# A change to a kernel

A Trainium2 kernel in raw Bass. Each change is traced through the code before it is run; then its result is given, and at the end why.

## The inputs

From the reference program:

~~~python
D_MODEL = 1024
BATCH = 1
SEQ = 256
DEPTH = 2
D_FF = 2816
D_MIX = D_MODEL
POOL_CH = D_MIX // 2
POOL_WINDOWS = (2, 4, 8, 16)
POOL_GROUPS = len(POOL_WINDOWS)
POOL_GC = POOL_CH // POOL_GROUPS
CONV_CH = D_MIX - POOL_CH
CONV_WIDTH = 31
AB_IN = POOL_CH + 2 * CONV_CH
SGU_CH = D_MIX
SGU_HEADS = 8
SGU_HC = SGU_CH // SGU_HEADS
CHUNK = 128
N_EVEN = (DEPTH + 1) // 2
N_ODD = DEPTH // 2
EPS = 1e-6
kernel_name = "hybrid_pool_conv_sgu_macaron"
_drawn_inputs = setup_inputs
def setup_inputs(seed: int = 0) -> dict:
    key = jax.random.key(seed)
    ks = iter(jax.random.split(key, 32))
    def nrm(shape, scale):
        return jax.random.normal(next(ks), shape, jnp.float32) * scale
    def gain(shape):
        return 1.0 + nrm(shape, 0.05)
    return {
        "x": nrm((BATCH, SEQ, D_MODEL), 1.0),
        "ffn1_norm": gain((DEPTH, D_MODEL)),
        "ffn1_w_in": nrm((DEPTH, D_MODEL, 2 * D_FF), D_MODEL ** -0.5),
        "ffn1_w_out": nrm((DEPTH, D_FF, D_MODEL), D_FF ** -0.5),
        "mix_norm": gain((DEPTH, D_MODEL)),
        "ffn2_norm": gain((DEPTH, D_MODEL)),
        "ffn2_w_in": nrm((DEPTH, D_MODEL, 2 * D_FF), D_MODEL ** -0.5),
        "ffn2_w_out": nrm((DEPTH, D_FF, D_MODEL), D_FF ** -0.5),
        "ab_w_in": nrm((N_EVEN, D_MODEL, AB_IN), D_MODEL ** -0.5),
        "pool_w": nrm((N_EVEN, POOL_GROUPS, POOL_GC, POOL_GC), POOL_GC ** -0.5),
        "pool_b": nrm((N_EVEN, POOL_GROUPS, POOL_GC), 0.02),
        "pool_scale": 0.5 + nrm((N_EVEN, POOL_CH), 0.05),
        "conv_w": nrm((N_EVEN, CONV_WIDTH, CONV_CH), CONV_WIDTH ** -0.5),
        "conv_b": nrm((N_EVEN, CONV_CH), 0.02),
        "conv_ln_g": gain((N_EVEN, CONV_CH)),
        "conv_ln_b": nrm((N_EVEN, CONV_CH), 0.02),
        "ab_w_out": nrm((N_EVEN, D_MIX, D_MODEL), D_MIX ** -0.5),
        "sgu_w_in": nrm((N_ODD, D_MODEL, 2 * SGU_CH), D_MODEL ** -0.5),
        "sgu_ln_g": gain((N_ODD, SGU_CH)),
        "sgu_ln_b": nrm((N_ODD, SGU_CH), 0.02),
        "sgu_w": nrm((N_ODD, SGU_HEADS, CHUNK, CHUNK), CHUNK ** -0.5),
        "sgu_b": 1.0 + nrm((N_ODD, SGU_HEADS, CHUNK), 0.05),
        "sgu_w_out": nrm((N_ODD, SGU_CH, D_MODEL), SGU_CH ** -0.5),
        "final_norm": gain((D_MODEL,)),
    }
def setup_inputs(seed=0):
    import zlib
    import numpy as np
    out = dict(_drawn_inputs(seed))
    spreads = {}
    factors = {'pool_b': 7.805,
     'conv_b': 3.172,
     'conv_ln_b': 6.462,
     'sgu_ln_g': 3.727,
     'sgu_ln_b': 8.0,
     'sgu_b': 3.485}
    for name, (base, spread) in spreads.items():
        noise = np.random.default_rng([zlib.crc32(name.encode()), seed]).standard_normal(out[name].shape)
        drawn = base * np.exp(spread * noise) if base else spread * noise
        out[name] = __import__('jax').numpy.asarray(drawn.astype(out[name].dtype))
    for name, factor in factors.items():
        out[name] = (out[name] * factor).astype(out[name].dtype)
    return out
~~~

## The kernel

This version passes the check below. Parts that the changes do not touch are left out, as marked.

~~~python
from contextlib import ExitStack
import concourse.bass as bass
from concourse import mybir
ALU = mybir.AluOpType
ACT = mybir.ActivationFunctionType
F32 = mybir.dt.float32
F32R = mybir.dt.float32r
I32 = mybir.dt.int32
P = 128
EPS = 1e-6
POOL_WINDOWS = (2, 4, 8, 16)
# ... lines 12 to 17 stand in the diff
    return count if i is None else i * per + count
def hybrid_trunk(nc, x, ffn1_norm, ffn1_w_in, ffn1_w_out, mix_norm, ffn2_norm, ffn2_w_in, ffn2_w_out,
                 ab_w_in, pool_w, pool_b, pool_scale, conv_w, conv_b, conv_ln_g, conv_ln_b, ab_w_out,
                 sgu_w_in, sgu_ln_g, sgu_ln_b, sgu_w, sgu_b, sgu_w_out, final_norm, out):
    _, T, D = x.shape
    TT = T // P
    KD = D // P
    FF = ffn1_w_out.shape[1]
    STEPS = FF // WIDTH
    POOL_CH = pool_scale.shape[1]
    CONV_CH = conv_b.shape[1]
    TAPS = conv_w.shape[1]
    CT = CONV_CH // P
# ... lines 31 to 36 left out
    stages = [("ffn", ffn1_w_in[0], ffn1_w_out[0], ffn1_norm[0]), ("mix0", None, None, mix_norm[0]),
              ("ffn", ffn2_w_in[0], ffn2_w_out[0], ffn2_norm[0]),
              ("ffn", ffn1_w_in[1], ffn1_w_out[1], ffn1_norm[1]), ("mix1", None, None, mix_norm[1]),
              ("ffn", ffn2_w_in[1], ffn2_w_out[1], ffn2_norm[1])]
# ... lines 41 to 56 stand in the diff
        if kind == "mix0":
            order += [("pooled", 0), ("pooled", 1), ("pool", 0), ("pool", 1), "var", "spread"]
        if kind == "mix1":
            order += [("spatial_w", 0), ("spatial_w", 1)] + [("spatial", j) for j in range(4)]
    small = {name: n for n, name in enumerate(order)}
    with ExitStack() as ctx:
        def sb(name, shape, dt=F32):
            return ctx.enter_context(nc.sbuf_tensor(name, shape, dt))
        def sem(name):
            return ctx.enter_context(nc.semaphore(name))
        raw = sb("raw", [P, RAW, SLAB])
        w_hi = sb("w_hi", [P, RING, SLAB], F32R)
        w_lo = sb("w_lo", [P, RING, SLAB], F32R)
        xres = sb("xres", [P, TT, D])
        xs = sb("xs", [P, TT, D])
        xn_hi = sb("xn_hi", [P, KD, T], F32R)
        xn_lo = sb("xn_lo", [P, KD, T], F32R)
        act_hi = sb("act_hi", [P, KD, T], F32R)
        act_lo = sb("act_lo", [P, KD, T], F32R)
        sgh = sb("sgh", [P, 2, 2, T])
        gain = sb("gain", [P, 2, D])
        scratch = sb("scratch", [P, 6144])
        ident = sb("ident", [P, P])
# ... lines 80 to 85 left out
        cnt_i = sb("cnt_i", [P, 16], I32)
        share = sb("share", [P, G, 16])
        pool_bias = sb("pool_bias", [P, G])
# ... lines 89 to 100 stand in the diff
        LEAD = TAPS - 1
        o = 0
# ... lines 103 to 110 left out
        conv_in = space(CT * (LEAD + T)).rearrange("p (c t) -> p c t", c=CT)
# ... lines 112 to 121 left out
        DIAGS = 2 * D // P
# ... lines 123 to 136 left out
        raw_landed = [sem(f"raw_landed{i}") for i in range(RAW)]
        hi_half = sem("hi_half")
        lo_half = sem("lo_half")
        hi_split = sem("hi_split")
# ... lines 141 to 146 stand in the diff
        h_done = sem("h_done")
        consts = sem("consts")
# ... lines 149 to 156 left out
        small_full = sem("small_full")
        small_free = sem("small_free")
# ... lines 159 to 180 left out
        scaled = [sem(f"scaled{h}") for h in range(2)]
        out_landed = sem("out_landed")
# ... lines 183 to 193 stand in the diff
                if k == 3:
                    sp.wait_ge(slab_used, base[2])
                sp.dma_start(gain[:, k % 2, :], gains[k].rearrange("(a d) -> a d", a=1).broadcast_to([P, D]))\
                    .then_inc(gain_landed[k % 2], 16)
            def in_view(w):
# ... lines 199 to 222 stand in the diff
                        sp.dma_start(tap_rows, conv_w[0]).then_inc(mix0_landed, 16)
                        rows = [pool_b[0], pool_scale[0].rearrange("(c p) -> c p", p=P),
# ... lines 225 to 227 left out
                        for r, src in enumerate(rows):
                            sp.dma_start(col_rows[r * CT:(r + 1) * CT, :], src).then_inc(mix0_landed, 16)
                    with sp.Fori(1, (STEPS - 3) // 2) as i:
                        turn(i, i)
                    if k == 2:
                        sp.wait_ge(slab_used, base[2])
# ... lines 234 to 237 left out
                        sp.dma_start(scratch[:, 4096:4096 + HEADS * P],
                                     sgu_b[0].rearrange("(a h) s -> a (h s)", a=1).broadcast_to([P, HEADS * P]))\
# ... lines 240 to 268 stand in the diff
                    sp.wait_ge(scaled[h], t + 1)
                    sp.dma_start(out[0, t * P:(t + 1) * P, h * HALF:(h + 1) * HALF],
                                 xs[:, t, h * HALF:(h + 1) * HALF]).then_inc(out_landed, 16)
            sp.wait_ge(out_landed, 16 * 2 * TT)
        @block.gpsimd
        def _(pool):
            pool.memset(minus_half[:, :], -0.5).then_inc(consts, 1)
            pool.memset(ident[:, :], 0.0).then_inc(consts, 1)
# ... lines 277 to 315 left out
            for k in range(len(stages) + 1):
# ... lines 317 to 320 left out
                kind = stages[k][0] if k < len(stages) else None
# ... lines 322 to 328 left out
                    root(0, TT)
        @block.scalar
# ... lines 331 to 337 stand in the diff
                if n == 0:
                    o = SLAB // 2
                    act.activation(w_hi[:, 0, 0:o], raw[:, 0, 0:o], ACT.Copy).then_inc(hi_half, 1)
                act.activation(w_hi[:, n % RING, o:], raw[:, n % RAW, o:], ACT.Copy).then_inc(hi_split, 1)
            def split_to(n):
                nonlocal nxt
                while nxt <= min(n, TOTAL - 1):
                    split(nxt)
                    nxt += 1
            def norm(k, t):
# ... lines 348 to 374 left out
            def gate(n, f, func, i=None, per=2):
                act.wait_ge(slab_used, at(n + 1, RING, i))
# ... lines 377 to 418 stand in the diff
                    act.wait_ge(consts, CONSTS)
                    act.activation(conv_in[:, 0:2, LEAD:], tp[n % 2][:, :].rearrange("p (j t) -> p j t", j=2),
                                   ACT.Copy).then_inc(small_free, 1)
                    split_to(b + 5)
                    def build_taps(lo, hi):
                        for m in range(lo, hi):
# ... lines 425 to 427 left out
                            act.activation(tap_diag(m), ident[:, :], ACT.Copy, scale=taps[:, c, q:q + 1])\
                                .then_inc(tap_built, 1)
                    gate(b + 2, f + 1, ACT.Sigmoid)
# ... lines 431 to 441 stand in the diff
                        n = small[("pooled", j)]
                        act.wait_ge(small_full, n + 1)
                        act.activation(pooled[:, 2 * j:2 * j + 2, :],
                                       tp[n % 2][:, :].rearrange("p (g t) -> p g t", g=2), ACT.Copy)\
                            .then_inc(small_free, 1)
                    build_taps(TAPS, TAPS + 8)
                    for j in range(2):
                        n = small[("pool", j)]
                        act.wait_ge(small_full, n + 1)
# ... lines 451 to 468 left out
                    for c in range(CT):
                        if c < 2:
                            act.wait_ge(yn_ready, 1)
                        else:
                            act.wait_ge(small_free, small["spread"] + 1)
                        act.activation(sq[:, c, :], y[:, c, :], ACT.Silu, bias=cols[:, 4, c:c + 1],
                                       scale=cols[:, 3, c:c + 1]).then_inc(post_ready, 1)
                        if c % 2:
                            act.wait_ge(post_ready, c + 1)
                            act.activation(act_hi[:, 3 + c:5 + c, :], sq[:, c - 1:c + 1, :], ACT.Copy)\
# ... lines 479 to 491 stand in the diff
                        act.wait_ge(slab_used, b + 5 + j)
                        act.activation(uT[:, 2 * j:2 * j + 2, :], bank[:, :, :], ACT.Gelu).then_inc(free, 1)
                        split_to(b + (10, 11, 11, 12)[j])
# ... lines 495 to 503 left out
        def _(dve):
# ... lines 505 to 518 left out
            def split_to(n):
                nonlocal nxt
                while nxt <= min(n, TOTAL - 1):
                    split(nxt)
                    nxt += 1
            def own(instruction):
                nonlocal steps
                steps += 1
                instruction.then_inc(dve_step, 1)
                return steps
# ... lines 529 to 560 left out
            def final(t):
# ... lines 562 to 564 left out
                for h in range(2):
# ... lines 566 to 571 left out
                    dve.scalar_tensor_tensor(out=xh, in0=acc[t][h][:, :], scalar=0.5, in1=xh,
                                             op0=ALU.mult, op1=ALU.add).then_inc(x_ready, 1)
# ... lines 574 to 580 left out
                root_wait(dve.tensor_scalar(ms_eps[:, t:t + 1], ms[:, t, 0:1], ms[:, t, 1:2], EPS,
                                            ALU.add, ALU.add))
# ... lines 583 to 598 stand in the diff
                dve.wait_ge(consts, CONSTS - 1)
                for g, w in enumerate(POOL_WINDOWS):
# ... lines 601 to 606 left out
            for k, (kind, *_) in enumerate(stages):
                b, f, e = base[k], fill0[k], ffn0[k]
                norm(k, 0)
                split_to(b)
                norm(k, 1)
# ... lines 612 to 642 stand in the diff
                        n = small["taps"]
                        dve.wait_ge(small_full, n + 1)
                        dve.tensor_copy(taps[:, :, :],
                                        tp[n % 2][:, 0:CT * TAPS].rearrange("p (c k) -> p c k", c=CT))\
                            .then_inc(small_free, 1)
                        n = small["columns"]
                        dve.wait_ge(small_full, n + 1)
                        dve.tensor_copy(cols[:, :, :], tp[n % 2][:, 0:5 * CT].rearrange("p (r c) -> p r c", c=CT))\
                            .then_inc(small_free, 1)
                        dve.wait_ge(small_free, n + 1)
# ... lines 653 to 659 stand in the diff
                    last = {}
                    def tap(c):
# ... lines 662 to 674 left out
                    dve.wait_ge(small_free, small[("hidden", k)] + 1)
# ... lines 676 to 682 stand in the diff
                        for c in (0, 2, 1) if q - 5 < TAPS - SHARED else (0, 1):
# ... lines 684 to 713 left out
                    dve.wait_ge(small_full, n + 1)
# ... lines 715 to 718 left out
                    for j in range(2):
                        dve.wait_ge(mix_hi, j + 3)
                        dve.tensor_tensor(act_lo[:, 4 + 2 * j:6 + 2 * j, :], sq[:, 2 * j:2 * j + 2, :],
                                          act_hi[:, 4 + 2 * j:6 + 2 * j, :].bitcast(F32), ALU.subtract)\
# ... lines 723 to 734 stand in the diff
                    dve.wait_ge(dve_step, s)
# ... lines 736 to 740 left out
                    for t in range(TT):
                        dve.wait_ge(dve_step, s - 1 + t)
                        dve.scalar_tensor_tensor(out=xs[:, t, :], in0=xs[:, t, :], scalar=rstd[:, t:t + 1],
                                                 in1=ln_b, op0=ALU.mult, op1=ALU.add).then_inc(v_ready, 1)
# ... lines 745 to 773 left out
        def _(pe):
            def three(dst, s_hi, s_lo, m_hi, m_lo, start, stop):
                pe.matmul(dst, s_hi, m_hi, start=start, stop=False)
                pe.matmul(dst, s_hi, m_lo, start=False, stop=False)
                return pe.matmul(dst, s_lo, m_hi, start=False, stop=stop)
            def slab_ready(n, i=None):
                pe.wait_ge(lo_split, at(n + 1, RING, i))
            def slab_in(n, bank, between=None):
                for j in range(2):
                    if between is not None and j == 1:
                        between()
                    for c in range(KD):
                        o = c * WIDTH + j * P
# ... lines 787 to 803 stand in the diff
                tok = slice(t * P, (t + 1) * P)
                for c in range(2):
                    if between is not None and c == 1:
                        between()
                    for h in range(2):
                        o = slice(c * D + h * HALF, c * D + (h + 1) * HALF)
                        mm = three(acc[t][h][:, :], act_hi[:, tile + c, tok], act_lo[:, tile + c, tok],
# ... lines 811 to 814 left out
            def small_bank(name):
                n = small[name]
                if n >= 2:
                    pe.wait_ge(small_free, n - 1)
                return tp[n % 2]
            def transposes(k, t, halves=(0, 1)):
                for h in halves:
                    bank = small_bank(("norm", k, t, h))
                    pe.wait_ge(xs_ready, 4 * k + 2 * t + h + 1)
                    for c in range(4):
# ... lines 825 to 850 stand in the diff
                for j in range(2):
                    for t in range(TT):
                        o = j * T + t * P
                        mm = pe.transpose(bank[:, o:o + P], sgh[:, 1, t, j * P:(j + 1) * P], ident[:, :])
                mm.then_inc(small_full, 1)
            def open_bank(n, which, f, i=None, per=2):
                bank, free = ((ga, ga_free), (ub, ub_free))[which]
                slab_ready(n, i)
                pe.wait_ge(free, at(f, per, i))
# ... lines 860 to 869 stand in the diff
                        between = half = None
                        if last and t == TT - 1:
                            if k + 1 < len(stages):
                                between = lambda: transposes(k + 1, 0)
                            else:
                                half = half_out
                        mm = slab_out(n, t, tile, start == n, last, between, half)
                        if t == TT - 1:
                            mm.then_inc(slab_used, 1)
                    if t == 0:
                        mm.then_inc(first_out, 1)
# ... lines 881 to 887 left out
            warm_up(WARM_UP)
# ... lines 889 to 919 stand in the diff
                        for c in range(CT):
                            mm = pe.transpose(bank[:, c * TAPS:(c + 1) * TAPS], tap_rows[:, c * P:(c + 1) * P],
                                              ident[0:TAPS, 0:TAPS])
                        mm.then_inc(small_full, 1)
# ... lines 924 to 939 stand in the diff
                            pe.wait_ge(tap_built, m + 1)
                            pe.matmul(ga[:, 0, :] if c == CT - 1 else ub[:, 1, :], tap_diag(m),
                                      conv_in[:, c, q:q + T], start=m in (0, TAPS),
                                      stop=q == TAPS - 1).then_inc(tap_used, 1)
                    pe.wait_ge(ub_free, f + 2)
                    pe.wait_ge(ga_free, f + 3)
                    convolve(0, DIAGS)
                    pe.wait_ge(window_done, 2)
                    pe.wait_ge(ub_free, f + 3)
                    for j in range(2):
                        bank = small_bank(("pooled", j))
# ... lines 951 to 976 left out
                    bank = small_bank("var")
                    for t in range(TT):
                        for c in range(CT):
                            if t == 0 and c % 2 == 0:
                                pe.wait_ge(sq_ready, c // 2 + 1)
                            mm = pe.matmul(bank[:, t:t + 1], sq[:, c, t * P:(t + 1) * P], avg[:, 0:1],
                                           start=c == 0, stop=c == CT - 1)
                    mm.then_inc(small_full, 1)
                    def spread():
                        bank = small_bank("spread")
                        pe.wait_ge(diag_ready, TT)
                        pe.matmul(bank[:, 0:T], ones[:, :], diag, start=True, stop=True).then_inc(small_full, 1)
                    slab_ready(b + 7)
                    pe.wait_ge(mix_ready, 2)
                    slab_out(b + 7, 0, 2, False, False, spread)
# ... lines 992 to 1005 stand in the diff
                        bank = small_bank(("spatial_w", j))
                        pe.wait_ge(mask_ready, 1)
                        for a in range(4):
                            mm = pe.transpose(bank[:, a * P:(a + 1) * P], spatial_w[:, 4 * j + a, :], ident[:, :])
                        mm.then_inc(small_full, 1)
                    full_in(b + 6, 0, f + 3)
                    def spatial(j):
                        bank = small_bank(("spatial", j))
                        pe.wait_ge(small_free, small[("spatial_w", 1)] + 1)
# ... lines 1015 to 1032 left out
def kernel(**inputs):
# ... lines 1034 to 1039 left out
    for name in _INS:
        a = _np.ascontiguousarray(inputs[name])
        arrays[f"in_{name}_dram"] = a
        args.append(nc.dram_tensor(f"in_{name}_dram", a.shape, _mybir.dt.from_np(a.dtype), kind="ExternalInput").ap())
    for i, (shape, dtype) in enumerate(_OUTS):
        dt = _mybir.dt.from_np(_np.dtype(dtype))
        args.append(nc.dram_tensor(f"out_{i}_dram", shape, dt, kind="ExternalOutput").ap())
# ... lines 1047 to 1050 left out
~~~

## The check

Each version is built for the chip and then run in the instruction-level simulator with its race detector on. The run must end, and the outputs must be finite and agree with the reference within bounds. A version can fail by a data race, a semaphore race, a deadlock, NaN or inf, wrong values, a read of memory that it has not written, or a refusal by the build. The simulator fills memory that was never written with NaN and refuses most reads of bytes that still belong to an earlier tile.

## Change 1, to the kernel above

~~~diff
--- before.py
+++ after.py
@@ -12,6 +12,7 @@
 WARM_UP = 14
 SLAB = 2048
 WIDTH = 256
+WIDE = 512
 RAW = 3
 RING = 6
 def at(count, per, i):
@@ -41,16 +42,20 @@
     gains = [s[3] for s in stages] + [final_norm]
     slabs_of = {"ffn": FFN_SLABS, "mix0": MIX0_SLABS, "mix1": MIX1_SLABS}
     banks_of = {"ffn": STEPS, "mix0": 4, "mix1": 4}
-    base, fill0, ffn0 = [0], [0], [0]
+    units_of = {"ffn": STEPS, "mix0": 2, "mix1": 2}
+    gated_of = {"ffn": 2 * STEPS, "mix0": 2, "mix1": 0}
+    base, fill0, ffn0, unit0, gated0 = [0], [0], [0], [0], [0]
     for kind, *_ in stages:
         base.append(base[-1] + slabs_of[kind])
         fill0.append(fill0[-1] + banks_of[kind])
         ffn0.append(ffn0[-1] + (STEPS if kind == "ffn" else 0))
+        unit0.append(unit0[-1] + units_of[kind])
+        gated0.append(gated0[-1] + gated_of[kind])
     TOTAL = base[-1]
     order = []
     for k, (kind, *_) in enumerate(stages):
         order += [("norm", k, t, h) for t in range(TT) for h in range(2)]
-        if kind != "mix1":
+        if kind == "mix0":
             order += [("hidden", k)]
         if k == 0:
             order += ["taps", "columns"]
@@ -89,12 +94,13 @@
         warm = sb("warm", [P, 1])
         taps = sb("taps", [P, CT, TAPS])
         cols = sb("cols", [P, 5, CT])
-        stats = sb("stats", [P, TT, 4, 6])
+        stats = sb("stats", [P, TT, 2, 6])
         mv = sb("mv", [P, TT, 2])
         ROOTS = 2 * (len(stages) + 1) + 2
         CONSTS = 11
         ga = ctx.enter_context(nc.psum_tensor("ga", [P, 2, T], F32))
         ub = ctx.enter_context(nc.psum_tensor("ub", [P, 2, T], F32))
+        row = [b[:, :, :].rearrange("p a b -> p (a b)") for b in (ga, ub)]
         acc = [[ctx.enter_context(nc.psum_tensor(f"acc{t}{h}", [P, HALF], F32)) for h in range(2)]
                for t in range(TT)]
         tp = [ctx.enter_context(nc.psum_tensor(f"tp{b}", [P, 512], F32)) for b in range(2)]
@@ -141,6 +147,9 @@
         lo_split = sem("lo_split")
         slab_used = sem("slab_used")
         first_out = sem("first_out")
+        first_rows = sem("first_rows")
+        gated = sem("gated")
+        hidden_full = sem("hidden_full")
         ga_free = sem("ga_free")
         ub_free = sem("ub_free")
         h_hi_done = sem("h_hi_done")
@@ -183,11 +192,27 @@
         block = ctx.enter_context(nc.Block())
         @block.sync
         def _(sp):
-            def load(n, src, i=None):
+            def load(n, dst, src, i=None):
                 if n >= RAW or i is not None:
                     sp.wait_ge(lo_split, at(n - RAW + 1, RING, i))
-                sp.dma_start(raw[:, n % RAW, :].rearrange("p (c n) -> p c n", n=src.shape[-1]), src)\
-                    .then_inc(raw_landed[n % RAW], 16)
+                for a in range(2):
+                    sp.dma_start(dst(raw[:, n % RAW, :])[a], src[a]).then_inc(raw_landed[n % RAW], 16)
+            def whole(slab, width):
+                both = slab.rearrange("p (c n) -> p c n", n=width)
+                k = SLAB // width // 2
+                return both[:, 0:k], both[:, k:2 * k]
+            def load_in(n, w, o, i=None):
+                src = in_view(w)[:, :, o:o + WIDTH]
+                load(n, lambda slab: whole(slab, WIDTH), (src[:, 0:KD // 2], src[:, KD // 2:]), i)
+            def load_out(n, w, c, i=None):
+                src = out_view(w)[:, c, :]
+                load(n, lambda slab: whole(slab, D), (src[:, 0:1], src[:, 1:2]), i)
+            def load_rows(n, w, half, o, i=None):
+                src = in_view(w)[:, 4 * half:4 * half + 4]
+                def columns(slab):
+                    both = slab.rearrange("p (c n) -> p c n", n=WIDE)
+                    return both[:, :, 0:WIDTH], both[:, :, WIDTH:]
+                load(n, columns, [src[:, :, c] for c in o], i)
             def gain_load(k):
                 if k >= 2:
                     sp.wait_ge(xs_ready, 4 * (k - 1))
@@ -199,24 +224,27 @@
                 return w.rearrange("(c p) n -> p c n", p=P)
             def out_view(w):
                 return w.rearrange("(c p) n -> p c n", p=P)
+            def pair(o, other, i=None):
+                if i is None:
+                    return slice(o, o + WIDTH), slice(o + other, o + other + WIDTH)
+                return bass.ds(i * (2 * WIDTH) + o, WIDTH), bass.ds(i * (2 * WIDTH) + (o + other), WIDTH)
             sp.dma_start(xres[:, 0, :], x[0, 0:P, :]).then_inc(x_landed[0], 16)
             for k, (kind, w_in, w_out, _) in enumerate(stages):
                 b = base[k]
                 if kind == "ffn":
-                    wi, wo = in_view(w_in), out_view(w_out)
                     if k == 0:
                         gain_load(0)
-                    load(b, wi[:, :, 0:WIDTH])
+                    load_rows(b, w_in, 0, pair(0, FF))
                     if k == 0:
                         for t in range(1, TT):
                             sp.dma_start(xres[:, t, :], x[0, t * P:(t + 1) * P, :]).then_inc(x_landed[t], 16)
-                    load(b + 1, wi[:, :, FF:FF + WIDTH])
+                    load_rows(b + 1, w_in, 1, pair(0, FF))
                     def turn(i, run):
                         for j in range(2):
                             n, s = b + 2 + 3 * j, 1 + j
-                            load(n, wi[:, :, bass.ds(i * (2 * WIDTH) + s * WIDTH, WIDTH)], run)
-                            load(n + 1, wi[:, :, bass.ds(i * (2 * WIDTH) + (FF + s * WIDTH), WIDTH)], run)
-                            load(n + 2, wo[:, bass.ds(i * 4 + 2 * (s - 1), 2), :], run)
+                            for a in range(2):
+                                load_rows(n + a, w_in, a, pair(s * WIDTH, FF, i), run)
+                            load_out(n + 2, w_out, bass.ds(i * 4 + 2 * (s - 1), 2), run)
                     turn(0, None)
                     if k == 0:
                         sp.dma_start(pw, pool_w[0].rearrange("g c d -> c g d")).then_inc(mix0_landed, 16)
@@ -240,29 +268,33 @@
                             .then_inc(mix1_landed, 16)
                     n = b + 2 + 3 * (STEPS - 3)
                     for s in (STEPS - 2, STEPS - 1):
-                        load(n, wi[:, :, s * WIDTH:(s + 1) * WIDTH])
-                        load(n + 1, wi[:, :, FF + s * WIDTH:FF + (s + 1) * WIDTH])
+                        for a in range(2):
+                            load_rows(n + a, w_in, a, pair(s * WIDTH, FF))
                         n += 2
                     for s in range(STEPS - 3, STEPS):
-                        load(n, wo[:, 2 * s:2 * s + 2, :])
+                        load_out(n, w_out, slice(2 * s, 2 * s + 2))
                         n += 1
                 elif kind == "mix0":
-                    wi, wo = in_view(ab_w_in[0]), out_view(ab_w_out[0])
                     gate, a = POOL_CH + CONV_CH, POOL_CH
-                    for j, c in enumerate((gate, a, gate + WIDTH, a + WIDTH, 0, WIDTH)):
-                        load(b + j, wi[:, :, c:c + WIDTH])
+                    for j in range(2):
+                        load_rows(b + j, ab_w_in[0], j, pair(gate, a - gate))
+                    for j, c in enumerate((gate + WIDTH, a + WIDTH)):
+                        load_in(b + 2 + j, ab_w_in[0], c)
+                    for j in range(2):
+                        load_rows(b + 4 + j, ab_w_in[0], j, pair(0, WIDTH))
                     for j in range(4):
-                        load(b + 6 + j, wo[:, 2 * j:2 * j + 2, :])
+                        load_out(b + 6 + j, ab_w_out[0], slice(2 * j, 2 * j + 2))
                 else:
-                    wi, wo = in_view(sgu_w_in[0]), out_view(sgu_w_out[0])
-                    for j in range(8):
-                        c = (D + j * WIDTH) if j < 4 else (j - 4) * WIDTH
-                        load(b + j, wi[:, :, c:c + WIDTH])
+                    for j in range(2):
+                        for a in range(2):
+                            load_rows(b + 2 * j + a, sgu_w_in[0], a, pair(D + j * WIDE, WIDTH))
+                    for j in range(4):
+                        load_in(b + 4 + j, sgu_w_in[0], j * WIDTH)
                     sp.wait_ge(slab_used, b)
                     sp.dma_start(spatial_w, sgu_w[0].rearrange("h s t -> s h t"))\
                         .then_inc(spatial_landed, 16)
                     for j in range(4):
-                        load(b + 8 + j, wo[:, 2 * j:2 * j + 2, :])
+                        load_out(b + 8 + j, sgu_w_out[0], slice(2 * j, 2 * j + 2))
                 gain_load(k + 1)
             for t in range(TT):
                 for h in range(2):
@@ -331,7 +363,7 @@
         def _(act):
             nxt = 0
             def split(n, i=None):
-                act.wait_ge(raw_landed[n % RAW], at(16 * (n // RAW + 1), 16 * RING // RAW, i))
+                act.wait_ge(raw_landed[n % RAW], at(32 * (n // RAW + 1), 32 * RING // RAW, i))
                 if n >= RING:
                     act.wait_ge(slab_used, at(n - RING + 1, RING, i))
                 o = 0
@@ -377,42 +409,53 @@
                 if f:
                     act.wait_ge(ub_free, at(f, per, i))
                 act.activation(sgh[:, 0, :, :], ga[:, :, :], func).then_inc(ga_free, 1)
-            def product_hi(slot, f, i=None):
-                act.wait_ge(ub_free, at(f + 1, 2, i))
-                act.activation(act_hi[:, 2 * slot:2 * slot + 2, :], sgh[:, 1, :, :], ACT.Copy)\
-                    .then_inc(h_hi_done, 1)
+            def gate_rows(t, n, r, f, func, i=None, per=2):
+                if t == 0:
+                    act.wait_ge(first_rows, at(r + 1, per, i))
+                else:
+                    act.wait_ge(slab_used, at(n + 2, RING, i))
+                if f:
+                    act.wait_ge((ga_free, ub_free)[t], at(f, per, i))
+                act.activation(sgh[:, 0, t, :], row[t][:, 0:WIDTH], func).then_inc(gated, 1)
+            def hidden_hi(slot, bank, e, i=None):
+                act.wait_ge(hidden_full, at(e + 1, 2, i))
+                act.activation(act_hi[:, 2 * slot:2 * slot + 2, :], tp[bank][:, :].rearrange("p (j t) -> p j t", j=2),
+                               ACT.Copy).then_inc(h_hi_done, 1)
             for k, (kind, *_) in enumerate(stages):
                 b, f = base[k], fill0[k]
                 norm(k, 0)
                 split_to(b)
                 norm(k, 1)
                 split_to(b + 3)
+                r, e = unit0[k], ffn0[k]
                 if kind == "ffn":
-                    gate(b, f, ACT.Silu)
+                    gate_rows(0, b, r, f, ACT.Silu)
                     split_to(b + 5)
-                    n = small[("hidden", k)]
-                    act.wait_ge(small_full, n + 1)
-                    act.activation(act_hi[:, 0:2, :], tp[n % 2][:, :].rearrange("p (j t) -> p j t", j=2), ACT.Copy)\
-                        .then_inc(h_hi_done, 1)
+                    gate_rows(1, b, r, f, ACT.Silu)
                     split_to(b + 7)
                     with act.Fori(0, (STEPS - 3) // 2) as i:
                         for j in range(2):
                             n, s = b + 2 + 3 * j, 1 + j
-                            gate(n, f + s, ACT.Silu, i)
+                            gate_rows(0, n, r + s, f + s, ACT.Silu, i)
+                            hidden_hi(j, j, e + j, i)
                             split(n + 6, i)
-                            product_hi(s % 2, f + s, i)
+                            gate_rows(1, n, r + s, f + s, ACT.Silu, i)
                             split(n + 7, i)
                             split(n + 8, i)
                     nxt += 3 * (STEPS - 3)
                     n = b + 2 + 3 * (STEPS - 3)
                     for s in (STEPS - 2, STEPS - 1):
-                        gate(n, f + s, ACT.Silu)
+                        gate_rows(0, n, r + s, f + s, ACT.Silu)
+                        hidden_hi((s - 1) % 2, (s - 1) % 2, e + s - 1)
                         split_to(n + 6)
-                        product_hi(1 if s == STEPS - 2 else 2, f + s)
+                        gate_rows(1, n, r + s, f + s, ACT.Silu)
+                        if s == STEPS - 1:
+                            hidden_hi(2, 0, e + s)
                         split_to(n + 7)
                         n += 2
                 elif kind == "mix0":
-                    gate(b, f, ACT.Sigmoid)
+                    gate_rows(0, b, r, f, ACT.Sigmoid)
+                    gate_rows(1, b, r, f, ACT.Sigmoid)
                     split_to(b + 4)
                     n = small[("hidden", k)]
                     act.wait_ge(small_full, n + 1)
@@ -431,11 +474,13 @@
                     act.wait_ge(cols_ready, 1)
                     build_taps(0, DIAGS)
                     split_to(b + 6)
-                    for j, (bank, free) in enumerate(((ga, ga_free), (ub, ub_free))):
-                        act.wait_ge(slab_used, b + 5 + j)
-                        act.activation(u[:, :, j * WIDTH:(j + 1) * WIDTH], bank[:, :, :], ACT.Copy)\
-                            .then_inc(free, 1)
-                        split_to(b + 7 + j)
+                    for t in range(TT):
+                        if t == 0:
+                            act.wait_ge(first_rows, r + 2)
+                        else:
+                            act.wait_ge(slab_used, b + 6)
+                        act.activation(u[:, t, :], row[t], ACT.Copy).then_inc((ga_free, ub_free)[t], 1)
+                        split_to(b + 7 + t)
                     act.activation(warm[:, :], ident[:, 0:1], ACT.Silu)
                     build_taps(DIAGS, TAPS)
                     for j in range(2):
@@ -479,13 +524,16 @@
                                 .then_inc(mix_hi, 1)
                     split_to(b + 11)
                 else:
-                    for j in range(4):
-                        bank, free = ((ga, ga_free), (ub, ub_free))[j % 2]
-                        act.wait_ge(slab_used, b + j + 1)
-                        act.wait_ge(small_full, small[("norm", k, 1, 1)] + 1)
-                        act.activation(xs[:, :, j * WIDTH:(j + 1) * WIDTH], bank[:, :, :], ACT.Gelu)\
-                            .then_inc(free, 1)
-                        split_to(b + (4, 7, 8, 9)[j])
+                    for j in range(2):
+                        for t in range(TT):
+                            if t == 0:
+                                act.wait_ge(first_rows, r + j + 1)
+                            else:
+                                act.wait_ge(slab_used, b + 2 * j + 2)
+                            act.wait_ge(small_full, small[("norm", k, 1, 1)] + 1)
+                            act.activation(xs[:, t, j * WIDE:(j + 1) * WIDE], row[t], ACT.Gelu)\
+                                .then_inc((ga_free, ub_free)[t], 1)
+                            split_to(b + (4, 7, 8, 9)[2 * j + t])
                     act.wait_ge(mix1_landed, 16 * 3)
                     for j in range(4):
                         bank, free = ((ga, ga_free), (ub, ub_free))[j % 2]
@@ -583,16 +631,20 @@
                 dve.wait_ge(gained, 2 * t + 1)
                 dve.tensor_scalar(xs[:, t, 0:HALF], xs[:, t, 0:HALF], rstd[:, t:t + 1], None, ALU.mult)\
                     .then_inc(scaled[0], 1)
-            def product(n, f, e=0, i=None, out=None):
-                if e:
-                    dve.wait_ge(h_done, at(e, 2, i))
-                dve.wait_ge(slab_used, at(n + 1, RING, i))
-                dve.wait_ge(ga_free, at(f + 1, 2, i))
-                dve.tensor_tensor(sgh[:, 1, :, :] if out is None else out, ub[:, :, :], sgh[:, 0, :, :],
-                                  ALU.mult).then_inc(ub_free, 1)
-            def product_lo(slot, e, i=None):
+            def product(n, f, out):
+                dve.wait_ge(slab_used, n + 1)
+                dve.wait_ge(ga_free, f + 1)
+                dve.tensor_tensor(out, ub[:, :, :], sgh[:, 0, :, :], ALU.mult).then_inc(ub_free, 1)
+            def product_rows(t, g, e=0, i=None):
+                if e and t == 0:
+                    dve.wait_ge(hidden_full, at(e, 2, i))
+                dve.wait_ge(gated, at(g + t + 1, 4, i))
+                dve.tensor_tensor(sgh[:, 1, t, :], row[t][:, WIDTH:WIDE], sgh[:, 0, t, :], ALU.mult)\
+                    .then_inc((ga_free, ub_free)[t], 1)
+            def hidden_lo(slot, bank, e, i=None):
                 dve.wait_ge(h_hi_done, at(e + 1, 2, i))
-                dve.tensor_tensor(act_lo[:, 2 * slot:2 * slot + 2, :], sgh[:, 1, :, :],
+                dve.tensor_tensor(act_lo[:, 2 * slot:2 * slot + 2, :],
+                                  tp[bank][:, :].rearrange("p (j t) -> p j t", j=2),
                                   act_hi[:, 2 * slot:2 * slot + 2, :].bitcast(F32), ALU.subtract)\
                     .then_inc(h_done, 1)
             def shares():
@@ -612,31 +664,30 @@
                 split_to(b + 3)
                 if k == 0:
                     shares()
+                g = gated0[k]
                 if kind == "ffn":
-                    split_to(b + 4)
-                    product(b + 1, f, e)
+                    product_rows(0, g, e)
                     split_to(b + 5)
-                    n = small[("hidden", k)]
-                    dve.wait_ge(h_hi_done, e + 1)
-                    dve.tensor_tensor(act_lo[:, 0:2, :], tp[n % 2][:, :].rearrange("p (j t) -> p j t", j=2),
-                                      act_hi[:, 0:2, :].bitcast(F32), ALU.subtract).then_inc(h_done, 1)
-                    dve.wait_ge(h_done, e + 1)
-                    dve.engine_nop().then_inc(small_free, 1)
+                    product_rows(1, g)
                     split_to(b + 7)
                     with dve.Fori(0, (STEPS - 3) // 2) as i:
                         for j in range(2):
                             n, s = b + 2 + 3 * j, 1 + j
+                            product_rows(0, g + 2 * s, e + s, i)
+                            hidden_lo(j, j, e + j, i)
                             split(n + 6, i)
-                            product(n + 1, f + s, e + s, i)
-                            product_lo(s % 2, e + s, i)
+                            product_rows(1, g + 2 * s, e + s, i)
                             split(n + 7, i)
                             split(n + 8, i)
                     nxt += 3 * (STEPS - 3)
                     n = b + 2 + 3 * (STEPS - 3)
                     for s in (STEPS - 2, STEPS - 1):
+                        product_rows(0, g + 2 * s, e + s)
+                        hidden_lo((s - 1) % 2, (s - 1) % 2, e + s - 1)
                         split_to(n + 6)
-                        product(n + 1, f + s, e + s)
-                        product_lo(1 if s == STEPS - 2 else 2, e + s)
+                        product_rows(1, g + 2 * s)
+                        if s == STEPS - 1:
+                            hidden_lo(2, 0, e + s)
                         split_to(n + 7)
                         n += 2
                     if k == 0:
@@ -653,7 +704,8 @@
                         dve.tensor_tensor(pool_bias[:, :], cols[:, 0, :], cols[:, 1, :], ALU.mult)\
                             .then_inc(cols_ready, 1)
                 elif kind == "mix0":
-                    product(b + 1, f, e)
+                    product_rows(0, g, e)
+                    product_rows(1, g)
                     split_to(b + 4)
                     added = 0
                     done = {c: 0 for c in range(CT - 1)}
@@ -676,7 +728,7 @@
                     for q in range(5):
                         tap(0)
                         tap(1)
-                    product(b + 3, f + 1, out=conv_in[:, 2:4, LEAD:])
+                    product(b + 3, f + 1, conv_in[:, 2:4, LEAD:])
                     split_to(b + 5)
                     dve.wait_ge(ub_free, f + 2)
                     for q in range(5, TAPS):
@@ -723,12 +775,11 @@
                             .then_inc(mix_ready, 1)
                     split_to(b + 11)
                 else:
-                    for j in range(4):
-                        free = (ga_free, ub_free)[j % 2]
-                        dve.wait_ge(free, f + j // 2 + 1)
+                    for j in range(2):
                         for t in range(TT):
-                            s = own(dve.bn_stats(stats[:, t, j, :], xs[:, t, j * WIDTH:(j + 1) * WIDTH]))
-                        split_to(b + (4, 7, 8, 8)[j])
+                            dve.wait_ge((ga_free, ub_free)[t], f + j + 1)
+                            s = own(dve.bn_stats(stats[:, t, j, :], xs[:, t, j * WIDE:(j + 1) * WIDE]))
+                            split_to(b + (4, 7, 8, 8)[2 * j + t])
                     dve.wait_ge(dve_step, s)
                     for t in range(TT):
                         s = own(dve.bn_aggr(mv[:, t, :], stats[:, t, :, :].rearrange("p a b -> p (a b)")))
@@ -787,17 +838,17 @@
                         mm = three(bank[:, j, :], w_hi[:, n % RING, o:o + P], w_lo[:, n % RING, o:o + P],
                                    xn_hi[:, c, :], xn_lo[:, c, :], c == 0, c == KD - 1)
                 return mm
-            def slab_in_rows(n, bank, t, fresh=None, between=None):
+            def rows_in(n, t, half, fresh=None, between=None):
                 tok = slice(t * P, (t + 1) * P)
-                for c in range(KD):
-                    if n == 0 and t == 0 and c == KD // 2:
+                if fresh is not None:
+                    pe.wait_ge(small_free, fresh + half + 1)
+                for a in range(4):
+                    if n == 0 and t == 0 and a == 2:
                         slab_ready(0)
-                    if fresh is not None and c % 4 == 0:
-                        pe.wait_ge(small_free, fresh + c // 4 + 1)
-                    if between is not None and c in between:
-                        between[c]()
-                    o = slice(c * WIDTH, (c + 1) * WIDTH)
-                    mm = three(bank[:, t, :], xn_hi[:, c, tok], xn_lo[:, c, tok], w_hi[:, n % RING, o],
+                    if between is not None and a in between:
+                        between[a]()
+                    c, o = 4 * half + a, slice(a * WIDE, (a + 1) * WIDE)
+                    mm = three(row[t], xn_hi[:, c, tok], xn_lo[:, c, tok], w_hi[:, n % RING, o],
                                w_lo[:, n % RING, o], c == 0, c == KD - 1)
                 return mm
             def slab_out(n, t, tile, start, stop, between=None, half=None):
@@ -825,26 +876,42 @@
                         o = h * HALF + c * P
                         mm = pe.transpose(bank[:, c * P:(c + 1) * P], xs[:, t, o:o + P], ident[:, :])
                     mm.then_inc(small_full, 1)
-            def first_pair(k, f):
+            def first_unit(k, f):
                 b = base[k]
-                pairs = [(t, a) for t in range(TT) for a in range(2)]
+                fresh = [small[("norm", k, t, 0)] for t in range(TT)]
+                late = {2: lambda: transposes(k, 1, (0,)), 3: lambda: transposes(k, 1, (1,))}
+                if f:
+                    pe.wait_ge(ga_free, f)
+                if b:
+                    slab_ready(b)
+                else:
+                    pe.wait_ge(lo_half, 1)
+                rows_in(b, 0, 0, fresh[0], late if k == 0 else None)
                 if k == 0:
-                    pairs.sort(key=lambda p: p[1])
-                for t, a in pairs:
-                    bank, free = ((ga, ga_free), (ub, ub_free))[a]
-                    if t == 0:
-                        if f:
-                            pe.wait_ge(free, f)
-                        if b + a:
-                            slab_ready(b + a)
-                        else:
-                            pe.wait_ge(lo_half, 1)
-                    between = None
-                    if (t, a) == (0, 0 if k == 0 else 1):
-                        between = {KD // 2: lambda: transposes(k, 1, (0,)), KD - 1: lambda: transposes(k, 1, (1,))}
-                    mm = slab_in_rows(b + a, bank, t, small[("norm", k, t, 0)] if a == 0 else None, between)
-                    if t == TT - 1:
-                        mm.then_inc(slab_used, 1)
+                    rows_in(b, 1, 0, fresh[1]).then_inc(slab_used, 1)
+                slab_ready(b + 1)
+                rows_in(b + 1, 0, 1, fresh[0], None if k == 0 else late).then_inc(first_rows, 1)
+                if k:
+                    pe.wait_ge(ub_free, f)
+                    rows_in(b, 1, 0, fresh[1]).then_inc(slab_used, 1)
+                rows_in(b + 1, 1, 1, fresh[1]).then_inc(slab_used, 1)
+            def unit(n, f, i=None, between=None):
+                slab_ready(n, i)
+                pe.wait_ge(ga_free, at(f, 2, i))
+                rows_in(n, 0, 0)
+                slab_ready(n + 1, i)
+                rows_in(n + 1, 0, 1).then_inc(first_rows, 1)
+                pe.wait_ge(ub_free, at(f, 2, i))
+                if between is not None:
+                    between()
+                rows_in(n, 1, 0).then_inc(slab_used, 1)
+                rows_in(n + 1, 1, 1).then_inc(slab_used, 1)
+            def turned(bank):
+                for j in range(2):
+                    for t in range(TT):
+                        o = j * T + t * P
+                        mm = pe.transpose(bank[:, o:o + P], sgh[:, 1, t, j * P:(j + 1) * P], ident[:, :])
+                mm.then_inc(hidden_full, 1)
             def hidden(k, f):
                 bank = small_bank(("hidden", k))
                 pe.wait_ge(ub_free, f + 1)
@@ -860,10 +927,12 @@
                 return bank
             def full_in(n, which, f, i=None, per=2):
                 slab_in(n, open_bank(n, which, f, i, per)).then_inc(slab_used, 1)
-            def tail(k, slabs, ready, start=None):
+            def tail(k, slabs, ready, start=None, late=None):
                 for t in range(TT):
                     for a, (n, tile) in enumerate(slabs):
                         last = a == len(slabs) - 1
+                        if t == 0 and a == 1 and late is not None:
+                            late()
                         if t == 0:
                             slab_ready(n)
                             ready(a)
@@ -889,31 +958,30 @@
             for k, (kind, *_) in enumerate(stages):
                 b, f, e = base[k], fill0[k], ffn0[k]
                 if kind == "ffn":
-                    first_pair(k, f)
+                    first_unit(k, f)
                     def step_out(n, slot, done, start, i=None):
                         slab_ready(n, i)
                         pe.wait_ge(h_done, at(done, 2, i))
                         for t in range(TT):
                             mm = slab_out(n, t, 2 * slot, start, False)
                         mm.then_inc(slab_used, 1)
-                    full_in(b + 2, 0, f + 1)
-                    hidden(k, f)
-                    full_in(b + 3, 1, f + 1)
-                    step_out(b + 4, 0, e + 1, True)
-                    full_in(b + 5, 0, f + 2)
-                    full_in(b + 6, 1, f + 2)
-                    step_out(b + 7, 1, e + 2, False)
+                    def step(j, start, i=None):
+                        n = b + 2 + 3 * j
+                        unit(n, f + 1 + j, i, lambda: turned(tp[j]))
+                        step_out(n + 2, j, e + 1 + j, start, i)
+                    step(0, True)
+                    step(1, False)
                     with pe.Fori(1, (STEPS - 3) // 2) as i:
-                        for j in range(2):
-                            n, s = b + 2 + 3 * j, 1 + j
-                            full_in(n, 0, f + s, i)
-                            full_in(n + 1, 1, f + s, i)
-                            step_out(n + 2, (s - 1) % 2, e + s, False, i)
+                        step(0, False, i)
+                        step(1, False, i)
                     n = b + 2 + 3 * (STEPS - 3)
                     for s in (STEPS - 2, STEPS - 1):
-                        full_in(n, 0, f + s)
-                        full_in(n + 1, 1, f + s)
+                        unit(n, f + s, None, lambda: turned(tp[(s - 1) % 2]))
                         n += 2
+                    def last_turned():
+                        pe.wait_ge(ga_free, f + STEPS)
+                        pe.wait_ge(ub_free, f + STEPS)
+                        turned(tp[0])
                     if k == 0:
                         pe.wait_ge(mix0_landed, 16 * 7)
                         bank = small_bank("taps")
@@ -924,16 +992,12 @@
                         pe.transpose(small_bank("columns")[:, 0:5 * CT], col_rows, ident[0:5 * CT, 0:5 * CT])\
                             .then_inc(small_full, 1)
                     tail(k, [(n + a, 2 * a) for a in range(3)],
-                         lambda a: pe.wait_ge(h_done, e + STEPS - 2 + a))
+                         lambda a: pe.wait_ge(h_done, e + STEPS - 2 + a), None, last_turned)
                 elif kind == "mix0":
-                    first_pair(k, f)
+                    first_unit(k, f)
                     slab_in(b + 2, open_bank(b + 2, 0, f + 1), lambda: hidden(k, f)).then_inc(slab_used, 1)
                     full_in(b + 3, 1, f + 1)
-                    for a in range(2):
-                        bank = open_bank(b + 4 + a, a, f + 2)
-                        for t in range(TT):
-                            mm = slab_in_rows(b + 4 + a, bank, t)
-                        mm.then_inc(slab_used, 1)
+                    unit(b + 4, f + 2)
                     def convolve(lo, hi):
                         for m in range(lo, hi):
                             c, q = pe_taps[m]
@@ -992,14 +1056,8 @@
                     slab_out(b + 7, 1, 2, False, False).then_inc(slab_used, 1)
                     tail(k, [(b + 8, 4), (b + 9, 6)], lambda a: pe.wait_ge(mix_ready, 3 + a))
                 else:
-                    first_pair(k, f)
-                    for j in range(2, 4):
-                        bank, free = ((ga, ga_free), (ub, ub_free))[j % 2]
-                        slab_ready(b + j)
-                        pe.wait_ge(free, f + 1)
-                        for t in range(TT):
-                            mm = slab_in_rows(b + j, bank, t)
-                        mm.then_inc(slab_used, 1)
+                    first_unit(k, f)
+                    unit(b + 2, f + 1)
                     full_in(b + 4, 0, f + 2)
                     full_in(b + 5, 1, f + 2)
                     for j in range(2):
~~~

### Trace

1. The hunks in order.
- Constants: `WIDE = 512`.
- Tables: `units_of`, `gated_of`, `unit0`, `gated0`. `("hidden", k)` stays in `order` only for mix0.
- `stats` shrinks to two chunks. `row` gives flat [P, 512] views of the banks `ga` and `ub`.
- New semaphores: `first_rows`, `gated`, `hidden_full`.
- SP: each slab comes by two DMAs. `load_rows`, `load_in`, `load_out` and `pair` give the layouts.
- ACT: the `raw_landed` step becomes 32. `gate_rows` and `hidden_hi` are new, and the `u` and `xs` evacuations go by token tile.
- DVE: `product_rows` and `hidden_lo` are new, and `bn_stats` takes 512 columns.
- PE: `rows_in`, `first_unit`, `unit`, `turned(bank)` and `last_turned` through `tail(..., late)`. The hidden transposes use `tp[0]` and `tp[1]` outside the `small` numbering.

2. Loads. STEPS = 2816 / 256 = 11. `load_rows(n, w, half, ...)` fills four rows of 512 columns, `[:, :, 0:WIDTH]` and `[:, :, WIDTH:]`. `rows_in` reads `c = 4 * half + a` at `a * WIDE`, which matches. mix0 uses `pair(1024, -512)`, giving gate then a; mix1 uses 512 adjacent columns. Does a partial count let a split start early? Slot 0 receives 16 + 16, and ACT waits for 32 * (n // 3 + 1). The Trainium skill (DMA: Bandwidth & Descriptors) says only the full count means landed, and here the full count of both DMAs is awaited. In the loop, six slabs add 64 per slot, equal to `32 * RING // RAW`. The next load into the slot waits for `lo_split`. The DVE split body is left out.

3. Matmul shape and group. `row[t]` is 512 fp32, one 2 KiB bank, with N = 512. `start` is set only at c == 0, and the bank holds that single group. The Trainium skill (PSUM) limits one output to one bank and lets `first_mm` clear the bank; both suit this layout.

4. Unit handshake, s = 1. PE waits `ga_free >= f+1`, fills `ga` and increments `first_rows` to r+2. ACT waits for r+2 and writes `sgh[:, 0, 0]`, taking `gated` to g+3. DVE waits g+2+0+1 = g+3, reads the upper half of `ga` and increments `ga_free`. For t = 1, ACT waits `slab_used >= n+2`, the increment of the last `rows_in`. At i = 3, j = 1 the unit is s = 8; the `gated` stride of 4 and the `first_rows` stride of 2 per trip fit.

5. May `product_rows(0)` overwrite `sgh[:, 1]` under the transposes? For s it waits `hidden_full >= e+s`, which is s turns done. PE turns product s-1 after `ub_free >= f+s`, before the second token tile, and does not need the current product. There is neither a cycle nor an overwrite here.

6. Reuse of `tp` inside the loop. Product p goes to `tp[p % 2]`. `step_out` for p waits `h_done` at e+p+1, given by `hidden_lo`, which itself follows `hidden_hi`. That wait stands before the next turn into the same bank. On entry, `rows_in(b + 1, 1, 1, fresh[1])` waits until the fourth norm bank is free. The loop is covered for p = 0 to 7.

7. After the loop no `step_out` stands between units 9 and 10. Unit 9 turns p = 8 into `tp[0]`; unit 10 turns p = 9 into `tp[1]`. In unit 10 PE waits `ub_free >= f+10`, incremented by `product_rows(1)` of s = 9. That is issued on DVE behind `hidden_lo(0, 0, e+8)`, and the Trainium skill (PSUM) calls the VectorE queue strict FIFO and says that an increment attached to an engine instruction fires on its completion. The reads of p = 8 are therefore finished.

8. The same question for p = 9 at k = 0. Waits on PE after `turned(tp[1])` in unit 10: the two `rows_in` calls have none, then come `pe.wait_ge(mix0_landed, 16 * 7)` and `small_bank("taps")`. The order is now four norms (0..3), taps = 4, columns = 5. Taps waits `small_free >= 3` and writes `tp[0]`. Columns waits `small_free >= 4`, already met by the norms, and writes `tp[1][:, 0:20]`.

9. Who reads `tp[1]` then? ACT `hidden_hi(1, 1, e+9)` and DVE `hidden_lo(1, 1, e+9)`, both released by `hidden_full = e+10` from the turn in unit 10. Their completion shows in `h_hi_done` and `h_done >= e+10`. PE's first wait on `h_done >= e+10` is at a = 1 of `tail`, after the columns transpose. Does another wait imply it? `ga_free >= f+11` and `ub_free >= f+11` appear only in `last_turned`, later still. `mix0_landed` comes from DMAs issued after `turn(0, None)`. `lo_split` for unit 10 was waited on before its turn. Nothing orders the PE write of `tp[1]` after these two reads. It is an unordered write after read in one PSUM bank and, if ACT or DVE lags, a bank collision. Twenty-four 512-column matmuls lie between, so real overlap is unlikely, but the order is missing on every schedule.

10. Taps in `tp[0]`. PE writes taps, then columns, then in `tail` calls `late()`, which runs `turned(tp[0])` for p = 10. DVE reads taps only in the `if k == 0:` block behind the steps, that is behind `hidden_lo(2, 0, e+10)`. That op waits `h_hi_done >= e+11`, which needs the `hidden_full` of this very turn. So `tp[0]` always holds hidden values when `dve.tensor_copy(taps[:, :, :], ...)` reads columns 0 to 123. `small_full >= 5` was raised by the earlier write and protects nothing. This read is ordered through `hidden_full` and `h_hi_done`, so it is no race, but the convolution gets wrong, finite weights.

11. Deadlock there? Norm 6 for k = 1 waits `small_free >= 5`, given by the taps copy, which waits only for the last turn. `late` stands at t = 0, a = 1, before the norm transposes at t = 1. Nothing circles.

12. Remaining places. mix0 has `ga_free` increments from the row product, gate and `u`, three before the fourth fill, as `f + 3` expects. Its `product_rows(0)` waits `hidden_full >= 11`, met after `last_turned`. In mix1, two row evacuations and two by `uT` give four per stage over the pair of banks. `bn_stats` reads 512 columns after `ga_free` or `ub_free` at f+j+1, as ACT increments them. In later feed-forward stages no taps block exists, so step 9 does not recur.

13. Two faults stand, both in stage 0. The columns transpose into `tp[1]`, unordered with `hidden_hi` and `hidden_lo` of product 9, is met first and should be reported by the race detector. The overwritten taps in `tp[0]` are certain too, but would show only in later values. The forecast is a data race, with wrong values as the alternative should the detector judge only by actual overlap.

Verdict before the run: it fails with a data race (chance of passing: 3 in 100).

### Result

The version failed with a data race.

~~~text
PsumBankConflict: PSUM bank conflict (core 0): PE WRITE(tp1) and the earlier Activation READ(tp1) both use PSUM bank 7, partitions 0-31, and nothing orders them: the earlier instruction is Activation instruction #74 and engine PE is only synchronized with Activation instructions through #71.
Prior Instruction I-906 : ACT Activation wait:S[hidden_full]>=10 out=[dt.float32r@act_hi_set+512:[[2048, 128], [1, 512]]] in=[dt.float32@tp1_set:[[512, 128], [1, 512]], 0, 1, 0] func=ActivationFunctionType.Copy  update:S[h_hi_done]++1
Current Instruction I-3072 :  PE Matmult wait:S[small_free]>=4 out=[dt.float32@tp1_set:[[512, 128], [1, 20]]] in=[dt.float32@ident_set:[[128, 20], [1, 20]], dt.float32@scratch_set+4216:[[6144, 20], [1, 128]]] start_tensor_calc=True stop_tensor_calc=True is_transpose=True tile_size=(32, 128) tile_position=(0, 0)  update:S[small_full]++1
~~~

## Trying a fix

Step 9: PE's write is the 20-column columns transpose after `small_free` 4; the Activation read is product 9's `hidden_hi` (`hidden_full` 10). Step 10's lost taps belong here too. Both transposes need `h_done >= e + STEPS`, which `tail` first awaits at `a == 2`, after `last_turned`.

~~~diff
--- before.py
+++ after.py
@@ -983,5 +983,8 @@
                         pe.wait_ge(ub_free, f + STEPS)
                         turned(tp[0])
-                    if k == 0:
+                    def hidden_ready(a):
+                        pe.wait_ge(h_done, e + STEPS - 2 + a)
+                        if k != 0 or a != 2:
+                            return
                         pe.wait_ge(mix0_landed, 16 * 7)
                         bank = small_bank("taps")
@@ -993,5 +996,5 @@
                             .then_inc(small_full, 1)
                     tail(k, [(n + a, 2 * a) for a in range(3)],
-                         lambda a: pe.wait_ge(h_done, e + STEPS - 2 + a), None, last_turned)
+                         hidden_ready, None, last_turned)
                 elif kind == "mix0":
                     first_unit(k, f)
~~~

At `a == 2` all eleven `hidden_lo` operations have completed, and each followed its `hidden_hi`, so both banks are free and `last_turned` can no longer overwrite the taps. The numbering is unchanged: norm 6 still waits for the taps copy. That copy needs only `small_full` 5, raised before the norm transposes at `t == 1`, so no cycle appears. The remaining risk is a later fault in stages that the first run never reached. Chance of passing: 85 in 100.

The patched version passed the check.

In that run the detector reported no unordered pair and the values agreed with the reference; it was a simulator run, not one on a chip. The patch cures both faults and adds no new wait. "Both transposes need `h_done >= e + STEPS`" is too strong: columns in `tp[1]` needs only `e + STEPS - 1`. The patch gives up issuing both transposes before the tail's first two `slab_out` calls.

## Why change 1 failed

The message's rule decides: two engines on one bank and partitions need an order. Before the change the hidden bank had its own `small` number and a `small_free` increment after its reads; now `small_bank` counts only the norm banks there. A chip is exposed too: its hardware does not arbitrate or stall, and an overlap raises `PSUM_COLLISION`. How often accesses would overlap was not run.

The trace in hindsight. Steps 8 and 9 decided it. The message confirms the ACT pair; the DVE pair, `hidden_lo(1, 1, e + 9)`, follows from the code but is unnamed. One detail of step 9 is false: `last_turned` is not "later still" than the `h_done` wait at a = 1, because `tail` calls `late()` before `ready(a)`. Its `ub_free` wait follows `hidden_lo(1, 1, e + 9)` on DVE and so already covers the ACT read, but it too stands after the columns transpose, so the conclusion holds.

Step 12 is false in "two row evacuations and two by `uT` give four per stage over the pair of banks". Each of the two loops makes four evacuations, eight over the pair and four on each bank, which agrees with `banks_of`.

Step 10's second fault, `turned(tp[0])` over uncopied taps, follows from the code but was not run by itself, as the race stopped the version first. The patched version lacks it: taps are written after the last hidden product has been read out, and the next numbered write to `tp[0]`, norm 6, waits `small_free` >= 5 for the copy. Step 2 left the DVE split open because its lines are left out.

To carry over. When a change takes some users of a rotating PSUM bank out of the numbering that guards it, check at each remaining numbered write that its own wait or an earlier one on its engine covers the last unnumbered readers, and that each unnumbered write is ordered after the numbered data has been copied out.
